# A change to a kernel

A Trainium2 kernel in raw Bass. Each change is traced through the code before it is run; then its result is given, and at the end why.

## The inputs

From the reference program:

~~~python
D_MODEL = 2048
BATCH = 1
SEQ = 512
DEPTH = 2
DEC_BATCH = 1
DEC_SEQ = 64
PAST_LEN = 512
CHUNK = 64
Q_BLOCK = 128
N_A_LAYERS = DEPTH // 2
N_B_LAYERS = DEPTH - N_A_LAYERS
FOX_HEADS = 16
FOX_HEAD_DIM = D_MODEL // FOX_HEADS
FOX_WIDTH = FOX_HEADS * FOX_HEAD_DIM
FOX_IN = 4 * FOX_WIDTH + FOX_HEADS
FOX_FORGET_BIAS = 3.0
MLA_HEADS = 16
Q_LORA_RANK = 512
KV_LORA_RANK = 512
QK_NOPE_DIM = 128
QK_ROPE_DIM = 64
V_HEAD_DIM = 128
MLA_WIDTH = MLA_HEADS * V_HEAD_DIM
MLA_IN = Q_LORA_RANK + MLA_WIDTH
MLA_SCALE = (QK_NOPE_DIM + QK_ROPE_DIM) ** -0.5
FOX_SCALE = FOX_HEAD_DIM ** -0.5
ROPE_THETA = 10000.0
NORM_EPS = 1e-6
NEG_INF = -1e30
kernel_name = 'yoco_fox_mla_streaming_encoder'
~~~

The reference program's inputs, by name, type and shape:

~~~text
x_prompt: float32 [1, 512, 2048]
x_sample: float32 [1, 64, 2048]
cache_fox_k: float32 [1, 1, 512, 16, 128]
cache_fox_v: float32 [1, 1, 512, 16, 128]
cache_fox_logf: float32 [1, 1, 512, 16]
cache_mla_ckv: float32 [1, 512, 512]
cache_mla_krope: float32 [1, 512, 64]
fox_norm_g: float32 [1, 2048]
fox_w_in: float32 [1, 2048, 8208]
fox_b_f: float32 [1, 16]
fox_q_norm_g: float32 [1, 128]
fox_k_norm_g: float32 [1, 128]
fox_w_out: float32 [1, 2048, 2048]
kv_norm_g: float32 [2048]
mla_w_dkv: float32 [2048, 576]
mla_ckv_norm_g: float32 [512]
mla_krope_norm_g: float32 [64]
mla_w_ukv: float32 [512, 16, 256]
mla_knope_norm_g: float32 [128]
mla_norm_g: float32 [1, 2048]
mla_w_in: float32 [1, 2048, 2560]
mla_qa_norm_g: float32 [1, 512]
mla_w_uq: float32 [1, 512, 16, 192]
mla_qnope_norm_g: float32 [1, 128]
mla_qrope_norm_g: float32 [1, 64]
mla_w_out: float32 [1, 2048, 2048]
~~~

## The kernel

This version passes the check below. Parts that the changes do not touch are left out, as marked.

~~~python
from contextlib import ExitStack
import numpy as np
import concourse.bass as bass
from concourse import mybir
F32 = mybir.dt.float32
F32R = mybir.dt.float32r
BF16 = mybir.dt.bfloat16
ALU = mybir.AluOpType
ACT = mybir.ActivationFunctionType
AX = mybir.AxisListType
P = 128
D_MODEL, SEQ, NEW, PAST = 2048, 512, 64, 512
HEADS, HD = 16, 128
LAT, ROPE = 512, 64
# ... lines 15 to 23 left out
SM = NT
KT = D_MODEL // P
LT = LAT // P
UK = 2
RAW_FOX = 2
TIME = SEQ + PAST + NEW
SAMP = PAST + NEW
BR = HD + ROPE
class Sig:
    def __init__(self, sem, per=1, unit=1, credit=0, ahead=0):
        self.sem, self.per, self.unit, self.credit, self.ahead = sem, per, unit, credit, ahead
# ... lines 35 to 44 left out
        return eng.matmul(out, x, ident, start=True, stop=True)
    return eng.transpose(out, x, ident)
def steps(eng, n, body):
    body(0, n == 1)
    if n > 2:
        with eng.Fori(1, n - 1) as i:
            body(i, False)
    if n > 1:
        body(n - 1, True)
class Core:
    def __init__(self, nc, ctx, dram):
        self.nc, self.ctx, self.dram = nc, ctx, dram
        self.base = (nc.sbuf_base + 63) // 64 * 64
        self.limit = nc.sbuf_usable_end
        self.X = self.base
        self.Y = self.X + 73728
        self.W = self.Y + 40960
        self.bank = [ctx.enter_context(nc.psum_tensor(f"bank{b}", [P, 512], F32)) for b in range(8)]
        self.used = []
# ... lines 64 to 75 left out
    def sem(self, name, per=1, unit=1, credit=0, ahead=0):
# ... lines 77 to 88 left out
class Gemm:
    def __init__(self, c, tag, src, steps_, units, kk, n, raw, act, gain, place, slots=2, wplace=None):
        self.slots = slots
        self.c, self.src, self.steps, self.units, self.kk, self.n, self.raws = c, src, steps_, units, kk, n, raw
        self.hi, self.lo, self.smp = act
        self.gain = gain
        assert units % raw == 0 or raw >= units * steps_
        self.raw = [place(f"{tag}_raw{i}", [P, kk, n]) for i in range(raw)]
        place = wplace or place
        self.whi = [place(f"{tag}_whi{i}", [P, kk, n], F32R) for i in range(slots)]
        self.wlo = [place(f"{tag}_wlo{i}", [P, kk, n], F32R) for i in range(slots)]
        self.arrived = [c.sem(f"{tag}_arrived{i}", units // raw, 16) for i in range(raw)]
        self.w_hi = c.sem(f"{tag}_w_hi", units)
        self.w_lo = c.sem(f"{tag}_w_lo", units)
        self.used = c.sem(f"{tag}_used", units)
        self.done = c.sem(f"{tag}_done", NT)
    def load(self, eng, h, u):
        self.w_lo.wait(eng, h, u - self.raws + 1)
        eng.dma_start(self.raw[u % self.raws][:], self.src[h, u]).then_inc(self.arrived[u % self.raws].sem, 16)
# ... lines 108 to 110 left out
        raw, hi = self.raw[u % self.raws], self.whi[u % self.slots]
# ... lines 112 to 120 left out
        raw, hi, lo = self.raw[u % self.raws], self.whi[u % self.slots], self.wlo[u % self.slots]
# ... lines 122 to 130 left out
    def multiply(self, eng, h, u, t):
        out = self.c.bank[t][:, 0:self.n]
        whi, wlo = self.whi[u % self.slots], self.wlo[u % self.slots]
        first, last = u == 0, u == self.units - 1
        for k in range(self.kk):
# ... lines 136 to 141 left out
            for i, (a, w) in enumerate(pairs):
                op = eng.matmul(out, a, w[:, k, :], start=(first and k == 0 and i == 0),
                                stop=(last and k == self.kk - 1 and i == len(pairs) - 1))
        if t == SM:
            op.then_inc(self.used.sem, 1)
        elif last:
            op.then_inc(self.done.sem, 1)
# ... lines 149 to 156 stand in the diff
        self.hi_out = c.sem(f"{tag}_hi_out")
        self.lo_out = c.sem(f"{tag}_lo_out")
    def jobs(self):
        out, last = [], {}
        for k in range(self.kt):
            out.append((self.banks[k % len(self.banks)], [k], False))
# ... lines 163 to 168 stand in the diff
        return full
    def views(self, b, ks, s):
# ... lines 171 to 173 left out
        src = self.c.bank[b][:, 0:4 * NEW].rearrange("p (k t) -> p k t", k=4)
        return src, self.smp[:, ks[0]:ks[0] + 4, 0:NEW], self.smp[:, ks[0]:ks[0] + 4, NEW:2 * NEW]
    def pe(self, eng, part=slice(None)):
        for i, b, ks, s, prev in self.jobs()[part]:
            if prev is not None:
                eng.wait_ge(self.lo_out.sem, prev + 1)
            for j, k in enumerate(ks):
                if s:
                    op = eng.transpose(self.c.bank[b][:, j * NEW:(j + 1) * NEW],
                                       self.src[0:NEW, SM, k * P:(k + 1) * P], self.ident[0:NEW, 0:NEW])
                else:
                    for t in range(NT):
                        op = eng.transpose(self.c.bank[b][:, t * P:(t + 1) * P],
                                           self.src[:, t, k * P:(k + 1) * P], self.ident[:, :])
            op.then_inc(self.turned.sem, 1)
    def act(self, eng, part=slice(None)):
        for i, b, ks, s, _ in self.jobs()[part]:
            src, hi, lo = self.views(b, ks, s)
            eng.wait_ge(self.turned.sem, i + 1)
            eng.activation(hi, src, ACT.Copy).then_inc(self.hi_out.sem, 1)
    def dve(self, eng, part=slice(None)):
        for i, b, ks, s, _ in self.jobs()[part]:
            src, hi, lo = self.views(b, ks, s)
            eng.wait_ge(self.hi_out.sem, i + 1)
            eng.tensor_tensor(lo, src, hi.bitcast(F32), ALU.subtract).then_inc(self.lo_out.sem, 1)
class Front:
# ... lines 200 to 202 left out
    def __init__(self, c, K, H, free_at):
        self.c, self.K = c, K
# ... lines 205 to 227 left out
        self.ss_mm, self.ss_out, self.root, self.rows = s("a_ss_mm"), s("a_ss_out"), s("a_root"), s("a_rows")
        self.row_mm, self.scaled = s("a_row_mm"), s("a_scaled")
        self.soft, self.logs, self.scan, self.f_neg, self.out = (s(f"a_{n}") for n in ("soft", "logs", "scan", "f_neg", "out"))
    def sp_start(self, sp, G):
        K, d = self.K, self.c.dram
# ... lines 233 to 239 left out
        sp.dma_start(K.ident[:], d["ident"]).then_inc(self.consts.sem, 16)
        for dst, name in K.loads:
            sp.dma_start(dst[:], d[name]).then_inc(self.consts.sem, 16)
        sp.dma_start(self.lf[:, SEQ:SEQ + PAST], d["cache_logf"]).then_inc(self.consts.sem, 16)
# ... lines 244 to 248 left out
    def sp_logf(self, sp):
        sp.dma_start(self.c.dram["out_logf"][:, 0:SEQ], self.lf[:, 0:SEQ]).then_inc(self.out.sem, 16)
        sp.dma_start(self.c.dram["out_logf"][:, SEQ:], self.lf[:, SEQ + PAST:]).then_inc(self.out.sem, 16)
    def pool(self, pool):
# ... lines 253 to 259 left out
        pool.tensor_tensor(self.K.rstd0[:], self.ss[:], self.half[:], ALU.pow).then_inc(self.root.sem, 1)
# ... lines 261 to 285 left out
    def dve_x(self, dve, u):
# ... lines 287 to 289 left out
        dve.tensor_tensor(self.smp[:, k, NEW:2 * NEW], self.xt[u][:, :, SEQ:], self.smp[:, k, 0:NEW].bitcast(F32),
                          ALU.subtract).then_inc(self.x_lo.sem, 1)
# ... lines 292 to 301 left out
    def dve_forget_weights(self, dve):
# ... lines 303 to 306 left out
        dve.tensor_tensor(self.wfs[:, :, 32:48], self.wf[:], self.wfs[:, :, 0:HEADS].bitcast(F32),
                          ALU.subtract).then_inc(self.wf_lo.sem, 1)
# ... lines 309 to 314 left out
    def dve_rows(self, dve):
        dve.wait_ge(self.root.sem, 1)
# ... lines 317 to 338 left out
    def dve_scan(self, dve):
        z, e, lf, F, one = self.z, self.e, self.lf, self.F, self.one
        dve.wait_ge(self.soft.sem, 2)
        dve.scalar_tensor_tensor(lf[:, 0:SEQ], z[:, 0:SEQ], 0.0, e[:, 0:SEQ], ALU.min, ALU.subtract).then_inc(self.logs.sem, 1)
        dve.scalar_tensor_tensor(lf[:, SEQ + PAST:], z[:, SEQ:], 0.0, e[:, SEQ:], ALU.min, ALU.subtract).then_inc(self.logs.sem, 1)
# ... lines 344 to 372 left out
        I = self.K.ident
# ... lines 374 to 380 left out
class Consts:
    def __init__(self, c):
# ... lines 383 to 385 left out
        self.ident = place("ident", [P, P])
# ... lines 387 to 401 left out
class FoxHead:
# ... lines 403 to 407 left out
    def __init__(self, c, K, place):
        self.c, self.K = c, K
        self.jobs = {n: (s, i) for i, (n, s) in enumerate(zip(self.NAMES, self.SLOTS))}
        self.slots = {False: dict(zip(self.NAMES, self.SLOTS)), True: dict(zip(self.NAMES, self.LAST))}
        self.raw = place("b_raw", [P, TT, 4, HD])
# ... lines 413 to 502 left out
    def act_split(self, eng, g, name):
        if name == "cache_k":
            self.ck_in.wait(eng, g, 1)
            eng.activation(self.nkhi[:, 0:PAST], self.ck[:], ACT.Copy).then_inc(self.hi_done.sem, 1)
            return
        self.wait_ready(eng, g, name)
        for src, hi, lo in self.split_views(name):
            op = eng.activation(hi, src, ACT.Copy)
        op.then_inc(self.hi_done.sem, 1)
    def dve_split(self, eng, g, name):
        self.hi_done.wait(eng, g, self.SPLITS.index(name) + 1)
        if name == "cache_k":
            eng.tensor_tensor(self.nklo[:, 0:PAST], self.ck[:], self.nkhi[:, 0:PAST].bitcast(F32),
                              ALU.subtract).then_inc(self.ck_lo.sem, 1)
            return
        for src, hi, lo in self.split_views(name):
# ... lines 519 to 532 left out
        raw = self.raw[0:NEW, SM, :, :].rearrange("p s d -> p (s d)")
# ... lines 534 to 573 left out
    def act_new_out_lo(self, eng, g):
        self.wait_ready(eng, g, "on")
        src = self.bank("on")[NEW:2 * NEW, 0:256].rearrange("p (a d) -> p a d", a=2)
        eng.activation(self.on_lo[:], src, ACT.Copy).then_inc(self.on_moved.sem, 1)
# ... lines 578 to 580 left out
    def dve_sums(self, eng, g):
        self.sq.wait(eng, g, 1)
        for n, t in ((P, slice(0, NT)), (NEW, slice(SM, TT))):
            op = eng.tensor_reduce(self.ss[0:n, 2 * t.start:2 * t.stop], self.qk2[0:n, t, :, :].rearrange("p t s d -> p (t s) d"),
                                   AX.X, ALU.add)
        op.then_inc(self.sums.sem, 1)
        self.sums.wait(eng, g, 1)
        eng.tensor_scalar(self.ss[:], self.ss[:], 1.0 / HD, EPS, ALU.mult, ALU.add).then_inc(self.var.sem, 1)
# ... lines 589 to 633 left out
    def dve_scale_gate(self, eng, g):
        self.wait_out_of(eng, g, "sb")
# ... lines 636 to 648 left out
    def dve_new_out(self, eng, g):
        self.on_moved.wait(eng, g, 1)
        src = self.bank("on")[0:NEW, 0:256].rearrange("p (a d) -> p a d", a=2)
# ... lines 652 to 656 left out
    def pe_job(self, eng, g, name):
        K, b = self.K, self.bank(name)
# ... lines 659 to 663 left out
        elif name in ("q", "k"):
            for t in range(NT):
                op = eng.transpose(b[:, t * P:(t + 1) * P], self.raw[:, t, "qk".index(name), :], K.ident[:, :])
        elif name in ("s0", "s1", "s2", "s3"):
# ... lines 668 to 674 left out
        elif name in ("sa", "sb"):
# ... lines 676 to 681 left out
        elif name == "pn":
            self.wait_out_of(eng, g, "sb")
# ... lines 684 to 714 left out
def block_b(c, K, proj):
# ... lines 716 to 718 left out
    G = Gemm(c, "b", d["w_fox"], HEADS, KT // UK, UK, 512, RAW_FOX, act, K.g_fox, place)
    H = FoxHead(c, K, place)
    A = Front(c, K, H, place.cur[0])
    o_all = K.o_fox
    U, R = G.units, G.raws
    cached = "cache_k"
    zero = H.zero
    with nc.Block() as block:
        @block.sync
        def _(sp):
# ... lines 729 to 765 left out
            for u in range(proj.G.raws):
                G.w_lo.wait(sp, HEADS - 1, U - proj.G.raws + u + 1)
# ... lines 768 to 801 left out
        def _(act_):
            def body(h, last, g):
                for s in range(5 * U):
# ... lines 805 to 820 left out
                        if s == 31:
                            act_.activation(H.warm[:], K.one_col[:], ACT.Tanh)
# ... lines 823 to 829 stand in the diff
                    if g is not None:
# ... lines 831 to 836 stand in the diff
                            H.act_tanh(act_, g)
                        for name, slot in H.slots[h is None].items():
                            if slot + 1 == s:
# ... lines 840 to 843 left out
                                elif name == "sb":
# ... lines 845 to 862 left out
                    if h is not None and s >= 5 * (U - 1) + 1:
                        t = s - 5 * (U - 1) - 1
                        if t == 0 and g is None:
                            act_.wait_ge(A.root.sem, 1)
# ... lines 867 to 884 left out
        def _(dve):
# ... lines 886 to 888 left out
            def body(h, last, g):
                for s in range(5 * U):
# ... lines 891 to 898 left out
                    if g is None:
# ... lines 900 to 907 left out
                        if s == 31:
# ... lines 909 to 915 stand in the diff
                    if g is not None:
# ... lines 917 to 922 stand in the diff
                            H.dve_values(dve, g)
# ... lines 924 to 995 left out
class OutProj:
    def __init__(self, c, K, tag, w, o, act, resid, base, finish, raw, lead, gplace=None, fplace=None):
        self.c, self.o, self.act, self.resid, self.lead = c, o, act, resid, lead
        self.ahead = None
        place = c.packer(base)
        self.G = Gemm(c, tag, w, D_MODEL // 512, KT // UK, UK, 512, raw, act, None, gplace or place)
        self.res = [place(f"{tag}_res{i}", [P, TT, 512]) for i in range(2)]
        self.tmp = place(f"{tag}_tmp", [NEW, 512])
        self.hi_o, self.lo_o = c.sem(f"{tag}_hi_o"), c.sem(f"{tag}_lo_o")
        self.res_in = [c.sem(f"{tag}_res_in{i}", 2, 16) for i in range(2)]
        self.moved, self.summed, self.rows_out = c.sem(f"{tag}_moved"), c.sem(f"{tag}_summed"), c.sem(f"{tag}_rows_out", TT)
        self.finish = finish(c, K, tag, fplace or place, self.rows_out)
# ... lines 1008 to 1011 left out
    def split_hi(self, act_, u):
        hi, _, smp = self.act
        k = slice(u * UK, (u + 1) * UK)
        act_.activation(hi[:, k, :], self.o[:, k, 0:SEQ], ACT.Copy)
        act_.activation(smp[:, k, 0:NEW], self.o[:, k, SEQ:SEQ + NEW], ACT.Copy).then_inc(self.hi_o.sem, 1)
        self.G.make_hi(act_, 0, u)
# ... lines 1018 to 1023 left out
    def split_rows_lo(self, dve, u):
# ... lines 1025 to 1027 left out
        dve.tensor_tensor(lo[:, k, :], self.o[:, k, 0:SEQ], hi[:, k, :].bitcast(F32), ALU.subtract).then_inc(self.lo_o.sem, 1)
    def split_new_lo(self, dve, u):
# ... lines 1030 to 1032 left out
        dve.tensor_tensor(smp[:, k, NEW:2 * NEW], self.o[:, k, SEQ:SEQ + NEW], smp[:, k, 0:NEW].bitcast(F32),
                          ALU.subtract).then_inc(self.lo_o.sem, 1)
    def split_lo(self, dve, u):
        hi, lo, smp = self.act
        k = slice(u * UK, (u + 1) * UK)
        dve.wait_ge(self.hi_o.sem, u + 1)
        dve.tensor_tensor(lo[:, k, :], self.o[:, k, 0:SEQ], hi[:, k, :].bitcast(F32), ALU.subtract)
        dve.tensor_tensor(smp[:, k, NEW:2 * NEW], self.o[:, k, SEQ:SEQ + NEW], smp[:, k, 0:NEW].bitcast(F32),
                          ALU.subtract).then_inc(self.lo_o.sem, 1)
        self.G.make_lo(dve, 0, u)
# ... lines 1043 to 1055 left out
    def block(self):
        c, G, F, res, tmp = self.c, self.G, self.finish, self.res, self.tmp
        moved, summed, rows_out, res_in = self.moved, self.summed, self.rows_out, self.res_in
        U, N = G.units, G.steps
# ... lines 1060 to 1151 left out
class FinishC:
    def __init__(self, c, K, tag, place, rows_out):
        self.c, self.K, self.rows_out = c, K, rows_out
        self.x1 = c.at("x1", [P, TT, D_MODEL], F32, c.Y)
        self.sq = place("c_squares", [P, TT, 512])
        self.ss4, self.ss2, self.ss = place("c_ss4", [P, TT, 4]), place("c_ss2", [P, TT, 2]), place("c_ss", [P, TT])
        self.half = place("c_half", [P, TT])
        self.T = Transposer(c, "c", self.x1, K.act, K.ident, KT, banks=(5, 6), smp_banks=(7,))
        self.squared = c.sem("c_squared", TT)
        self.stored = c.sem("c_stored", 2, 16)
        self.init, self.total = c.sem("c_init"), c.sem("c_total")
# ... lines 1163 to 1175 left out
        K = self.K
# ... lines 1177 to 1196 left out
    def part(self, u):
        a = 5 * (u // 2)
        return slice(0, 0) if u >= 6 else slice(a + 2, a + 5) if u % 2 else slice(a, a + 2)
    def act_unit(self, act_, u):
        self.T.act(act_, self.part(u))
    def dve_unit(self, dve, u):
        self.T.dve(dve, self.part(u))
# ... lines 1204 to 1215 stand in the diff
    def dve_tail(self, dve, ahead):
        for u in range(1, self.EARLY + 1):
            ahead.make_lo(dve, 0, u)
            self.T.dve(dve, self.BEHIND.get(u - 1, slice(0, 0)))
    def pe_tail(self, pe, ahead):
        for u in range(self.EARLY):
# ... lines 1222 to 1227 left out
class FinishG:
    def __init__(self, c, K, tag, place, rows_out):
        self.c, self.rows_out = c, rows_out
        self.y = [place(f"y{i}", [P, TT, 512]) for i in range(2)]
        self.stored = c.sem("g_stored", 2, 16)
# ... lines 1233 to 1253 left out
class Shared:
    def __init__(self, c):
# ... lines 1256 to 1263 left out
        self.kr = (w("kr_hi", [2 * ROPE, TIME], F32R), w("kr_lo", [2 * ROPE, TIME], F32R))
        self.f_base = w.cur[0]
        self.ql = (w("ql_hi", [P, LT, SEQ], F32R), w("ql_lo", [P, LT, SEQ], F32R), w("ql_smp", [P, LT, 2 * NEW], F32R))
# ... lines 1267 to 1270 left out
def rotate(eng, dst, x, cos, sin, tmp, wait_tmp, sig):
    H = ROPE // 2
    x1, x2 = x[..., 0:H], x[..., H:ROPE]
    for i, (a, b) in enumerate(((x1, cos), (x2, sin), (x2, cos), (x1, sin))):
        op = eng.tensor_tensor(tmp[i], a, b, ALU.mult)
    op.then_inc(sig.sem, 1)
    wait_tmp(eng)
    eng.tensor_tensor(dst[..., 0:H], tmp[0], tmp[1], ALU.subtract)
    return eng.tensor_tensor(dst[..., H:ROPE], tmp[2], tmp[3], ALU.add)
class Tail:
    pass
def block_de(c, K, S, fin, Gd, Gf):
# ... lines 1283 to 1286 left out
    Gm = Gemm(c, "m", d["w_mla"], 5, KT // UK, UK, 512, 2, K.act, K.g_mla, place, wplace=wide)
# ... lines 1288 to 1291 left out
    Ge = Gemm(c, "e", d["w_uq"], HEADS // 2, LT // UK, UK, 2 * BR, 1, S.ql, K.g_qa, place)
    assert place.cur[0] <= S.late_at
    U, N = KT // UK, HEADS // 2
    place = c.packer(S.late_at + 13824)
    raw = place("d_raw", [P, TT, LAT + ROPE])
    sq = c.at("d_sq", [P, TT, LAT + ROPE], F32, S.late_at)
    ss, rstd, half = place("d_ss", [P, 2 * TT]), place("d_rstd", [P, 2 * TT]), place("d_half", [P, 2 * TT])
    kr = place("d_kr", [P, TT, ROPE])
# ... lines 1300 to 1307 left out
    e_rt, tab = place("e_rt", [P, 4, 2, TT, H2]), place("e_tab", [P, 4, 2, TT, H2])
    e_ss, e_rstd, e_half = place("e_ss", [P, 2 * M]), place("e_rstd", [P, 2 * M]), place("e_half", [P, 2 * M])
# ... lines 1310 to 1317 stand in the diff
    added = s("d_added")
    sqd, sums, var, rst = s("d_sqd"), s("d_sums"), s("d_var", 2), s("d_rst")
# ... lines 1320 to 1322 left out
    kr_t, kr_hi, kr_lo = s("d_kr_t"), s("d_kr_hi"), s("d_kr_lo")
# ... lines 1324 to 1335 left out
    tail = Tail()
    tail.gates_stored = g_out
# ... lines 1338 to 1346 left out
    def root(pool, g):
        e_var.wait(pool, g, 2)
        pool.tensor_tensor(e_rstd[:], e_ss[:], e_half[:], ALU.pow).then_inc(e_rst.sem, 1)
    def rotate_queries(pool, g):
        sc.wait(pool, g, 2)
        e_out.wait(pool, g - 1, 2)
        x = flat(e_raw[g % 2][:])[:, :, HD:]
        for i, a in enumerate((0, H2, H2, 0)):
            op = pool.tensor_tensor(flat(e_rt[:, i, :, :, :]), x[:, :, a:a + H2], flat(tab[:, i, :, :, :]), ALU.mult)
        op.then_inc(e_prods.sem, 1)
        e_prods.wait(pool, g, 1)
        o, r4 = flat(q[:])[:, :, HD:], [flat(e_rt[:, i, :, :, :]) for i in range(4)]
        pool.tensor_tensor(o[:, :, 0:H2], r4[0], r4[1], ALU.subtract)
        pool.tensor_tensor(o[:, :, H2:], r4[2], r4[3], ALU.add).then_inc(done.sem, 1)
# ... lines 1361 to 1364 left out
    def dve_sum_up(dve, g):
        e_sqd.wait(dve, g, 1)
        v = flat(e_sq[:])
        dve.tensor_reduce(e_ss[:, 0:M], v[:, :, 0:HD], AX.X, ALU.add)
        dve.tensor_reduce(e_ss[:, M:], v[:, :, HD:], AX.X, ALU.add).then_inc(e_sums.sem, 1)
        e_sums.wait(dve, g, 1)
        dve.tensor_scalar(e_ss[:, 0:M], e_ss[:, 0:M], 1.0 / HD, EPS, ALU.mult, ALU.add).then_inc(e_var.sem, 1)
        dve.tensor_scalar(e_ss[:, M:], e_ss[:, M:], 1.0 / ROPE, EPS, ALU.mult, ALU.add).then_inc(e_var.sem, 1)
    def dve_scale(dve, g):
        e_rst.wait(dve, g, 1)
        v = flat(e_raw[g % 2][:])
        x = v[:, :, HD:]
        dve.tensor_tensor(x, x, wide_to(e_rstd[:, M:], ROPE), ALU.mult).then_inc(sc.sem, 1)
        e_out.wait(dve, g - 1, 2)
        dve.tensor_tensor(flat(q[:])[:, :, 0:HD], v[:, :, 0:HD], wide_to(e_rstd[:, 0:M], HD), ALU.mult).then_inc(sc.sem, 1)
    with nc.Block() as block:
        @block.sync
        def _(sp):
# ... lines 1383 to 1388 left out
            for G, n in seq:
                for u in left(G, n):
# ... lines 1391 to 1395 left out
                    if (G, n, u) == (Gm, 0, 4):
# ... lines 1397 to 1400 left out
                        sp.dma_start(d["out_kr"][:, 0:NT, :], kr[:, 0:NT, :]).then_inc(out.sem, 16)
                        sp.dma_start(d["out_kr"][0:NEW, SM, :], kr[0:NEW, SM, :]).then_inc(out.sem, 16)
# ... lines 1403 to 1410 left out
                    if (G, n, u) == (Ge, 6, 0):
                        Gm.w_lo.wait(sp, 4, U)
# ... lines 1413 to 1420 left out
        def _(pool):
# ... lines 1422 to 1424 left out
            pool.memset(S.kr[1][:].bitcast(F32), 0.0).then_inc(init.sem, 1)
# ... lines 1426 to 1434 left out
            pool.wait_ge(Tq.lo_out.sem, len(Tq.jobs()))
# ... lines 1436 to 1444 left out
            for i, (t, a) in enumerate(((S.cos, 0), (S.sin, H2), (S.cos, H2), (S.sin, 0))):
# ... lines 1446 to 1460 stand in the diff
                if G is Ge:
# ... lines 1462 to 1473 left out
                elif G is Gd or n == 0:
                    a, w = (n * 288, 288) if G is Gd else (0, LAT)
                    if (G, n) == (Gd, 0):
# ... lines 1477 to 1483 stand in the diff
                                        scale=K.rstd1[:, t:t + 1]).then_inc(took.sem, 1)
# ... lines 1485 to 1501 left out
            for j, (G, n) in enumerate(seq):
                for u in left(G, n):
                    if u > left(G, n).start:
                        G.make_hi(act_, n, u)
                    if G is Gm and n < 2 and u == 1:
# ... lines 1507 to 1510 left out
                    if (G, n, u) == (Gm, 0, 3):
# ... lines 1512 to 1526 stand in the diff
                        act_squares(act_, n - 1)
                    if (G, n, u) == (Ge, 7, 0):
                        act_.wait_ge(pc_in.sem, 16)
                        Gm.used.wait(act_, 4, U)
# ... lines 1531 to 1536 left out
        def _(dve):
# ... lines 1538 to 1563 left out
            for j, (G, n) in enumerate(seq):
                for u in left(G, n):
                    if u > left(G, n).start:
                        G.make_lo(dve, n, u)
                    if G is Gm and n < 2 and u == 2:
                        sqd.wait(dve, n, 1)
# ... lines 1570 to 1575 stand in the diff
                            x = raw[:, t, 0:LAT]
                            if n == 0:
# ... lines 1578 to 1581 left out
                    if (G, n, u) == (Gm, 0, 3):
# ... lines 1583 to 1587 left out
                        rotate(dve, kr[:, :, :], raw[:, :, LAT:], S.cos[:, 0, :, :], S.sin[:, 0, :, :],
                               [rt[:, i, :, :] for i in range(4)], lambda e: e.wait_ge(prods.sem, 1), prods).then_inc(kr_done.sem, 1)
                    if (G, n, u) == (Gm, 0, 4):
                        dve.wait_ge(init.sem, 3)
# ... lines 1592 to 1606 stand in the diff
                        dve_scale(dve, 2 * n - 3)
                    if G is Ge and n % 2 and u == 1:
                        dve_sum_up(dve, n - 1)
                    if (G, n, u) == (Ge, 7, 0):
                        dve.wait_ge(past_hi.sem, 2)
                        dve.tensor_tensor(S.pc[1][:], pc[:], S.pc[0][:].bitcast(F32), ALU.subtract).then_inc(past_lo.sem, 1)
# ... lines 1613 to 1622 stand in the diff
                last, m = seq[j - 1] if j else (None, 0)
                for u in left(G, n):
                    G.w_lo.wait(pe, n, u + 1)
                    if (G, n, u) == (Ge, 0, 0):
                        pe.wait_ge(Tq.lo_out.sem, len(Tq.jobs()))
                    for t in range(TT):
                        if u == 0 and last is Ge:
                            e_took.wait(pe, m, t + 1) if t < SM else e_took_smp.wait(pe, m, 1)
                        elif u == 0 and last is Gm and m:
                            gated.wait(pe, m - 1, t + 1)
                        elif u == 0 and last:
                            took.wait(pe, j - 1, t + 1) if t < SM else took_smp.wait(pe, j - 1, 1)
# ... lines 1635 to 1651 stand in the diff
             "p3", "T5", "pn", "p2", "p1", "T6", "on", "p0", "g", "T7", "ont", "qn", "qr", "o"]
    NEXT = ("qn", "qr")
    FINAL = ["kp", (0, 0), (0, 1), "s3", "ka", (0, 2), "s2", "new", (0, 3), "s1", "s0", (0, 4), "sa", "sb", (1, 0), (1, 1),
             "p3", (1, 2), "pn", "p2", "p1", (1, 3), (1, 4), (2, 0), "on", "p0", (2, 1), "g", (2, 2), "ont", (2, 3), (2, 4),
             (3, 0), "o", *((u, t) for u in range(3, KT // UK) for t in range(TT) if (u, t) != (3, 0))]
    JOBS = [n for n in ORDER if n[0] != "T"]
    SPLITS = ["kp", "ka", "new", "p3", "pn", "p2", "p1", "p0", "qn", "qr"]
    HALF = [slice(0, NT), slice(NT, 2 * NT + 1)]
    KV = 2 * NT + 1
    def __init__(self, c, K, S, G, xplace):
        self.c, self.K, self.S = c, K, S
        self.G = G
# ... lines 1664 to 1698 left out
        self.use = [sum(1 for i in range(len(self.JOBS)) if i % 3 == b) for b in range(3)]
# ... lines 1700 to 1767 left out
    def pe_tile(self, eng, h, tau, par):
        S, G = self.S, self.G
        whi, wlo = G.whi[par], G.wlo[par]
        bank = self.c.bank[tau // 2]
# ... lines 1772 to 1790 left out
        K, S, b, v = self.K, self.S, self.bank(name), self.v_own[par]
# ... lines 1792 to 1796 left out
        I = K.ident
# ... lines 1798 to 1807 left out
        elif name in ("kp", "ka"):
# ... lines 1809 to 1811 left out
        elif name in ("s0", "s1", "s2", "s3"):
# ... lines 1813 to 1819 left out
        elif name in ("sa", "sb"):
# ... lines 1821 to 1853 left out
    def act_job(self, eng, g, name, dst):
# ... lines 1855 to 1859 left out
        elif name in self.SPLITS:
# ... lines 1861 to 1869 left out
        elif name == "on":
            self.wait_ready(eng, g, name)
            src = self.bank(name)[NEW:2 * NEW, 0:256].rearrange("p (a d) -> p a d", a=2)
            eng.activation(self.on_lo[:], src, ACT.Copy).then_inc(self.on_moved.sem, 1)
# ... lines 1874 to 1903 left out
        G = self.G
# ... lines 1905 to 1908 left out
    def dve_weights(self, eng, h, par):
        G = self.G
        G.w_hi.wait(eng, h, 1)
        eng.tensor_tensor(G.wlo[par][:], G.raw[0][:], G.whi[par][:].bitcast(F32), ALU.subtract).then_inc(G.w_lo.sem, 1)
    def value_views(self, b, par):
# ... lines 1914 to 1916 left out
        src = self.c.bank[b][:, :].rearrange("p (t n) -> p t n", t=2)[:, :, HD:]
        return src, v[:, t:t + 2, 0, :], v[:, t:t + 2, 1, :]
    def act_values(self, eng, h, b, par):
        src, hi, _ = self.value_views(b, par)
        op = eng.activation(hi, src, ACT.Copy)
        op.then_inc(self.v_hi.sem, 1)
    def dve_job(self, eng, g, name, dst):
# ... lines 1924 to 1929 left out
        elif name in ("sa", "sb"):
# ... lines 1931 to 1946 left out
        elif name == "on":
            self.on_moved.wait(eng, g, 1)
            src = b[0:NEW, 0:256].rearrange("p (a d) -> p a d", a=2)
# ... lines 1950 to 1954 left out
    def dve_scale_gate(self, eng, g):
        self.wait_out_of(eng, g, "sb")
# ... lines 1957 to 1970 left out
    def dve_sums(self, eng, h, half):
        a, z = self.HALF[half].start, self.HALF[half].stop
        self.squared.wait(eng, h, half + 1)
        eng.tensor_scalar(self.ss[:, a:z], self.ss[:, a:z], 1.0 / HD, EPS, ALU.mult, ALU.add).then_inc(self.var.sem, 1)
    def dve_keys(self, eng, h, half):
        self.rst.wait(eng, h, half + 1)
        for t in range(self.HALF[half].start, self.HALF[half].stop):
            n = P if t < 2 * NT else NEW
            src = self.c.bank[t // 2][:, (t % 2) * 256:(t % 2) * 256 + HD] if t < 2 * NT else self.kv_new[:, 0:HD]
            op = eng.scalar_tensor_tensor(self.k[0:n, t, :], src, self.rstd[0:n, t:t + 1], self.S.gkn[0:n, :], ALU.mult, ALU.mult)
        op.then_inc(self.keys.sem, 1)
    def dve_values(self, eng, h, b, par):
        self.v_hi.wait(eng, h, b + 1)
        src, hi, lo = self.value_views(b, par)
        eng.tensor_tensor(lo, src, hi.bitcast(F32), ALU.subtract).then_inc(self.v_lo.sem, 1)
def block_f(c, K, S, G, tail):
# ... lines 1987 to 1989 left out
    H = MlaHead(c, K, S, G, xplace)
# ... lines 1991 to 1995 left out
    proj = OutProj(c, K, "g", d["w_out2"], o_all, act, d["x1"], S.f_base, FinishG, raw=2, lead=KT // UK,
# ... lines 1997 to 2002 stand in the diff
            def load_q(g):
                if started(g):
                    H.wait_ready(sp, g - 1, "new")
                sp.dma_start(H.q[:], d["queries"][g]).then_inc(H.q_in.sem, 16)
            def load_gate(g):
                if started(g):
                    H.wait_ready(sp, g - 1, "ont")
                cols = bass.ds(g * HD, HD) if not isinstance(g, int) else slice(g * HD, (g + 1) * HD)
# ... lines 2011 to 2021 stand in the diff
            G.w_lo.wait(sp, HEADS - 1, 1)
            for u in range(G2.raws):
                G2.load(sp, 0, u)
            load_q(HEADS - 1)
            load_gate(HEADS - 1)
            for u in range(U):
                proj.load_next(sp, 0, u)
            H.wait_ready(sp, HEADS - 1, "o")
            proj.load_res(sp, 0)
        @block.gpsimd
        def _(pool):
            pool.memset(H.ss[:], 1.0).then_inc(H.zero.sem, 1)
            pool.memset(H.rs[:], 1.0).then_inc(H.zero.sem, 1)
            pool.memset(H.half[:], -0.5).then_inc(H.zero.sem, 1)
# ... lines 2036 to 2049 stand in the diff
                for name in H.ORDER if h is not None else H.FINAL:
                    if isinstance(name, tuple):
                        u, t = name
                        if t == 2 and u + 1 < U - 1:
                            proj.split_hi(act_, u + 1)
                        if (u, t) == (U - 3, 2):
                            H.wait_out_of(act_, g, "o")
                            proj.split_rows_hi(act_, U - 1)
# ... lines 2058 to 2081 left out
                    if h is not None:
                        if name == "kp" and not last:
                            H.act_weights(act_, h + 1, 1 - par)
                        if name == "sb":
                            if g is not None:
                                H.wait_out_of(act_, g - 1, "o")
# ... lines 2088 to 2094 stand in the diff
            act_.wait_ge(H.zero.sem, 1)
            body(0, False, None, 0)
            act_.wait_ge(H.zero.sem, 7)
            with act_.Fori(0, HEADS // 2 - 1) as pair:
                body(pair * 2 + 1, False, pair * 2, 1)
                body(pair * 2 + 2, False, pair * 2 + 1, 0)
# ... lines 2101 to 2103 left out
        def _(dve):
            for bank_free in H.free:
                bank_free.grant(dve)
            def body(h, last, g, par):
# ... lines 2108 to 2114 stand in the diff
                            proj.split_new_lo(dve, U - 1)
                        if (u, t) == (U - 2, 2):
# ... lines 2117 to 2128 left out
                    elif name == "T8" and h is not None:
                        H.dve_new(dve, h)
# ... lines 2131 to 2158 stand in the diff
            body(None, True, HEADS - 1, 0)
        @block.tensor
        def _(pe):
            def body(h, last, g, par):
                for name in H.ORDER if h is not None else H.FINAL:
                    if isinstance(name, tuple):
                        u, t = name
                        if u == 0:
                            H.v_lo.wait(pe, g, t + 1)
                        proj.multiply(pe, u, t)
                    elif name in H.NEXT:
                        if h is not None:
                            H.pe_job(pe, h - 1, name, par)
                    elif name[0] != "T":
                        if g is not None:
                            H.pe_job(pe, g, name, 1 - par)
                    elif h is not None:
                        H.pe_tile(pe, h, int(name[1]), par)
# ... lines 2177 to 2184 left out
def program(nc, dram):
    with ExitStack() as ctx:
        c = Core(nc, ctx, dram)
        K = Consts(c)
        proj = OutProj(c, K, "c", dram["w_out1"], K.o_fox, K.act, dram["x"], c.W, FinishC, raw=RAW_FOX, lead=KT // UK)
# ... lines 2190 to 2192 left out
        S = Shared(c)
        Gd = Gemm(c, "d", dram["w_dkv"], 2, KT // UK, UK, 288, 2, K.act, K.g_kv, c.packer(S.late_at))
        proj.ahead = Gd
# ... lines 2196 to 2199 left out
        tail = block_de(c, K, S, proj.finish, Gd, Gf)
# ... lines 2201 to 2265 left out
def kernel(**inputs):
# ... lines 2267 to 2270 left out
    dram = {n: nc.dram_tensor(n, list(v.shape), F32, kind="ExternalInput").ap() for n, v in arrays.items()}
    dram.update({n: nc.dram_tensor(n, s, F32, kind="ExternalOutput").ap() for n, s in OUTS.items()})
    dram.update({n: nc.dram_tensor(n, s, F32, kind="Internal").ap() for n, s in SCRATCH.items()})
# ... lines 2274 to 2282 left out
~~~

## The check

Each version is built for the chip and then run in the instruction-level simulator with its race detector on. The run must end, and the outputs must be finite and agree with the reference within bounds. A version can fail by a data race, a semaphore race, a deadlock, NaN or inf, wrong values, a read of memory that it has not written, or a refusal by the build. The simulator fills memory that was never written with NaN and refuses most reads of bytes that still belong to an earlier tile. The race detector takes semaphore waits and drains, with what follows from them, as order. Queue order serves between TensorE's matmuls and transposes, except in the row-tile case below; on another engine it does not order a compute instruction's write after an earlier compute instruction's read, whatever the distance. It also counts as data races, when nothing orders them, two engines on one PSUM bank and 32-partition quadrant, reads included; two matmuls from different row tiles of one tiling mode into one bank and quadrant; and two Pool instructions in which different Q7 cores both read or both write the same 16 partitions, the cores being counted from each operand's start partition. A wait on an engine's compute instruction covers its earlier compute instructions. Most reads of SBUF or PSUM bytes last written under another tensor's name are refused, padding included.

## Change 1, to the kernel above

~~~diff
--- before.py
+++ after.py
@@ -149,8 +149,8 @@
 def three(hi_a, lo_a, hi_b, lo_b):
     return [(hi_a, hi_b), (hi_a, lo_b), (lo_a, hi_b)]
 class Transposer:
-    def __init__(self, c, tag, src, act, ident, kt, banks=(0, 1, 2, 3), smp_banks=(4, 5)):
-        self.banks, self.smp_banks = banks, smp_banks
+    def __init__(self, c, tag, src, act, ident, kt, banks=(0, 1, 2, 3), smp_banks=(4, 5), order=None):
+        self.banks, self.smp_banks, self.order = banks, smp_banks, order
         self.c, self.src, self.ident, self.kt = c, src, ident, kt
         self.hi, self.lo, self.smp = act
         self.turned = c.sem(f"{tag}_turned")
@@ -163,6 +163,8 @@
             if k % 4 == 3:
                 out.append((self.smp_banks[(k // 4) % len(self.smp_banks)], list(range(k - 3, k + 1)), True))
         full = []
+        if self.order:
+            out = [out[i] for i in self.order]
         for i, (b, ks, s) in enumerate(out):
             full.append((i, b, ks, s, last.get(b)))
             last[b] = i
@@ -823,7 +825,7 @@
                     if h is not None and last and s == 5 * (U - 1):
                         G.used.wait(act_, h, U - 1)
                         proj.split_hi(act_, 0)
-                    if h is None and (s == 0 or s > 5 and s % 5 == 1) and s // 5 + 1 < U - 1:
+                    if h is None and (s == 0 or s > 10 and s % 5 == 1) and s // 5 + 1 < U - 1:
                         proj.split_hi(act_, s // 5 + 1)
                     if h is None and s == 5 * (U - 2) + 1:
                         proj.G.make_hi(act_, 0, U - 1)
@@ -831,6 +833,8 @@
                         if s == 0:
                             H.act_squares(act_, g)
                             H.act_split(act_, g, cached)
+                            if h is None:
+                                proj.split_hi(act_, 2)
                         if s == 3:
                             H.act_values(act_, g)
                         if s == 4:
@@ -909,7 +913,7 @@
                             A.dve_scan(dve)
                     if h is not None and last and s == 5 * (U - 1):
                         proj.split_lo(dve, 0)
-                    if h is None and (s == 0 or s > 5 and s % 5 == 1) and s // 5 + 1 < U - 1:
+                    if h is None and (s == 0 or s > 10 and s % 5 == 1) and s // 5 + 1 < U - 1:
                         proj.split_lo(dve, s // 5 + 1)
                     if h is None and s == 5 * (U - 2) + 1:
                         proj.G.make_lo(dve, 0, U - 1)
@@ -917,6 +921,8 @@
                         if s == 0:
                             H.dve_sums(dve, g)
                             H.dve_split(dve, g, cached)
+                            if h is None:
+                                proj.split_lo(dve, 2)
                         if s == 2:
                             H.dve_norm(dve, g)
                         if s == 4:
@@ -1204,12 +1210,12 @@
     def pe_unit(self, pe, u):
         self.T.pe(pe, self.part(u))
     BEHIND = {1: slice(15, 17), 2: slice(17, 19), 3: slice(19, 20)}
-    EARLY = 6
+    EARLY = 7
     def act_tail(self, act_, ahead):
         for u in range(1, self.EARLY + 1):
             ahead.make_hi(act_, 0, u)
             self.T.act(act_, self.BEHIND.get(u - 1, slice(0, 0)))
-            if u == 4:
+            if u == 5:
                 self.act_step(act_, 3)
     def dve_ready(self, dve, n):
         pass
@@ -1310,8 +1316,10 @@
     assert place.cur[0] <= K.base, (place.cur[0], K.base)
     wide_to = lambda x, n: x.rearrange("p (m o) -> p m o", o=1).broadcast_to([P, M, n])
     flat = lambda y: y.rearrange("p h t d -> p (h t) d")
-    Tc = Transposer(c, "tc", raw, S.c, K.ident, LT, banks=(5, 6), smp_banks=(7,))
-    Tq = Transposer(c, "tq", raw, S.ql, K.ident, LT, banks=(5, 6), smp_banks=(7,))
+    Tc = Transposer(c, "tc", raw, S.c, K.ident, LT, banks=(5, 6), smp_banks=(7,), order=(0, 1, 4, 2, 3))
+    Tq = Transposer(c, "tq", raw, S.ql, K.ident, LT, banks=(5, 6), smp_banks=(7,), order=(0, 1, 4, 2, 3))
+    halves = {6: slice(0, 3), 7: slice(3, 5)}
+    kr_at = {6: (slice(SEQ + PAST, TIME), c.bank[7][0:ROPE, 4 * NEW:5 * NEW]), 7: (slice(0, SEQ), c.bank[7][0:ROPE, 0:SEQ])}
     s = c.sem
     init, loads, pc_in = s("d_init"), s("d_loads", unit=16), s("d_pc_in")
     took, took_lo, took_smp = s("d_took", NT), s("d_took_lo"), s("d_took_smp")
@@ -1446,15 +1454,10 @@
                 gain = S.gqr[:, a:a + H2].rearrange("p (o d) -> p o d", o=1).broadcast_to([P, M, H2])
                 pool.tensor_tensor(flat(tab[:, i, :, :, :]), flat(t[:]), gain, ALU.mult).then_inc(e_init.sem, 1)
             pool.wait_ge(e_init.sem, N_INIT)
-            for g in range(N - 1):
+            for g in range(N - 2):
                 root(pool, g)
-                if g < N - 2:
-                    rotate_queries(pool, g)
-            def begin(pool):
-                rotate_queries(pool, N - 2)
-                root(pool, N - 1)
-            tail.pool_begin = begin
-            tail.pool_end = lambda pool: rotate_queries(pool, N - 1)
+                rotate_queries(pool, g)
+            tail.root, tail.rotate = root, rotate_queries
         @block.scalar
         def _(act_):
             def take(G, n):
@@ -1477,7 +1480,7 @@
                         act_.wait_ge(init.sem, 3)
                     if G is Gm:
                         act_.wait_ge(out.sem, 64)
-                        act_.wait_ge(kr_lo.sem, 1)
+                        act_.wait_ge(kr_lo.sem, 2)
                     for t in range(NT):
                         G.done.wait(act_, n, t + 1)
                         act_.activation(raw[:, t, a:a + w], c.bank[t][:, 0:w], ACT.Copy,
@@ -1512,15 +1515,15 @@
                         act_.wait_ge(loads.sem, 16 * n_loads)
                         act_.activation(S.kr[0][0:ROPE, SEQ:SEQ + PAST], pkr[:], ACT.Copy)
                         act_.activation(S.kr[0][ROPE:, SEQ:SEQ + PAST], pkr[:], ACT.Copy).then_inc(past_hi.sem, 1)
-                    if (G, n, u) == (Gm, 0, 6):
-                        Tc.act(act_)
-                        act_.wait_ge(kr_t.sem, 2)
+                    if (G, n) == (Gm, 0) and u in halves:
+                        Tc.act(act_, halves[u])
+                        act_.wait_ge(kr_t.sem, u - 5)
+                        cols, src = kr_at[u]
                         for r in (slice(0, ROPE), slice(ROPE, 2 * ROPE)):
-                            act_.activation(S.kr[0][r, 0:SEQ], c.bank[5][0:ROPE, 0:SEQ], ACT.Copy)
-                            op = act_.activation(S.kr[0][r, SEQ + PAST:], c.bank[6][0:ROPE, 0:NEW], ACT.Copy)
+                            op = act_.activation(S.kr[0][r, cols], src, ACT.Copy)
                         op.then_inc(kr_hi.sem, 1)
-                    if (G, n, u) == (Gm, 1, 6):
-                        Tq.act(act_)
+                    if (G, n) == (Gm, 1) and u in halves:
+                        Tq.act(act_, halves[u])
                     if G is Gm and n >= 2 and u == 1:
                         act_squares(act_, 2 * n - 3)
                     if G is Ge and n % 2 and u == 1:
@@ -1570,6 +1573,7 @@
                         if n == 0:
                             dve.tensor_reduce(ss[:, TT:], sq[:, :, LAT:], AX.X, ALU.add)
                         dve.tensor_reduce(ss[:, 0:TT], sq[:, :, 0:LAT], AX.X, ALU.add).then_inc(sums.sem, 1)
+                    if G is Gm and n < 2 and u == 3:
                         rst.wait(dve, n, 1)
                         dve.wait_ge(loads.sem, 16 * n_loads)
                         for t in range(TT):
@@ -1592,15 +1596,14 @@
                         dve.wait_ge(past_hi.sem, 1)
                         dve.tensor_tensor(S.kr[1][0:ROPE, SEQ:SEQ + PAST], pkr[:], S.kr[0][0:ROPE, SEQ:SEQ + PAST].bitcast(F32),
                                           ALU.subtract).then_inc(past_lo.sem, 1)
-                    if (G, n, u) == (Gm, 0, 6):
-                        Tc.dve(dve)
-                        dve.wait_ge(kr_hi.sem, 1)
-                        dve.tensor_tensor(S.kr[1][0:ROPE, 0:SEQ], c.bank[5][0:ROPE, 0:SEQ],
-                                          S.kr[0][0:ROPE, 0:SEQ].bitcast(F32), ALU.subtract)
-                        dve.tensor_tensor(S.kr[1][0:ROPE, SEQ + PAST:], c.bank[6][0:ROPE, 0:NEW],
-                                          S.kr[0][0:ROPE, SEQ + PAST:].bitcast(F32), ALU.subtract).then_inc(kr_lo.sem, 1)
-                    if (G, n, u) == (Gm, 1, 6):
-                        Tq.dve(dve)
+                    if (G, n) == (Gm, 0) and u in halves:
+                        Tc.dve(dve, halves[u])
+                        dve.wait_ge(kr_hi.sem, u - 5)
+                        cols, src = kr_at[u]
+                        dve.tensor_tensor(S.kr[1][0:ROPE, cols], src, S.kr[0][0:ROPE, cols].bitcast(F32),
+                                          ALU.subtract).then_inc(kr_lo.sem, 1)
+                    if (G, n) == (Gm, 1) and u in halves:
+                        Tq.dve(dve, halves[u])
                     if G is Gm and n >= 2 and u == 1:
                         dve_sum_up(dve, 2 * n - 3)
                     if G is Gm and n >= 2 and u == 3:
@@ -1613,10 +1616,9 @@
                 nxt, m = seq[j + 1] if j + 1 < len(seq) else (Gf, 0)
                 nxt.make_lo(dve, m, 0)
                 take(G, n)
-                if G is Ge and n % 2:
+                if G is Ge and n % 2 and n < N - 1:
                     dve_scale(dve, n - 1)
-            tail.dve_sums = lambda dve: dve_sum_up(dve, N - 1)
-            tail.dve_scale = lambda dve: dve_scale(dve, N - 1)
+            tail.dve_sums, tail.dve_scale = dve_sum_up, dve_scale
         @block.tensor
         def _(pe):
             for j, (G, n) in enumerate(seq):
@@ -1635,17 +1637,22 @@
                         G.multiply(pe, n, u, t)
                     if (G, n, u) == (Gm, 0, 5):
                         pe.wait_ge(normed.sem, 1)
-                        Tc.pe(pe)
-                        pe.wait_ge(Tc.lo_out.sem, len(Tc.jobs()))
                         pe.wait_ge(kr_done.sem, 1)
+                        pe.transpose(kr_at[6][1], kr[0:NEW, SM, :], K.ident[0:NEW, 0:NEW]).then_inc(kr_t.sem, 1)
+                        Tc.pe(pe, halves[6])
+                    if (G, n, u) == (Gm, 0, 6):
+                        Tc.pe(pe, halves[7])
+                        pe.wait_ge(Tc.lo_out.sem, 3)
+                        pe.wait_ge(kr_lo.sem, 1)
                         for t in range(NT):
-                            op = pe.transpose(c.bank[5][0:ROPE, t * P:(t + 1) * P], kr[:, t, :], K.ident[:, :])
+                            op = pe.transpose(c.bank[7][0:ROPE, t * P:(t + 1) * P], kr[:, t, :], K.ident[:, :])
                         op.then_inc(kr_t.sem, 1)
-                        pe.transpose(c.bank[6][0:ROPE, 0:NEW], kr[0:NEW, SM, :], K.ident[0:NEW, 0:NEW]).then_inc(kr_t.sem, 1)
                     if (G, n, u) == (Gm, 1, 5):
                         pe.wait_ge(normed.sem, 2)
-                        pe.wait_ge(kr_lo.sem, 1)
-                        Tq.pe(pe)
+                        pe.wait_ge(kr_lo.sem, 2)
+                        Tq.pe(pe, halves[6])
+                    if (G, n, u) == (Gm, 1, 6):
+                        Tq.pe(pe, halves[7])
     return tail
 class MlaHead:
     ORDER = ["kp", "T0", "T1", "s3", "ka", "T2", "s2", "new", "T3", "s1", "s0", "T8", "sa", "sb", "T4",
@@ -1997,6 +2004,7 @@
                    gplace=lambda name, shape, dt=F32: c.at(name, shape, dt, next(homes)), fplace=c.packer(c.X + 36864))
     G2, U = proj.G, KT // UK
     started = lambda g: not isinstance(g, int) or g > 0
+    LAST_TWO = (HEADS // 2 - 2, HEADS // 2 - 1)
     with nc.Block() as block:
         @block.sync
         def _(sp):
@@ -2011,11 +2019,14 @@
                 for q, t in ((P, slice(0, NT)), (NEW, slice(SM, TT))):
                     sp.dma_start(H.gate[0:q, t, :], d["gates"][0:q, t, cols]).then_inc(H.g_in.sem, 16)
             G.load(sp, 1, 0)
-            tail.sp(sp, HEADS // 2 - 2)
             load_q(0)
-            tail.sp(sp, HEADS // 2 - 1)
             load_gate(0)
-            with sp.Fori(1, HEADS - 1) as h:
+            for h in (1, 2):
+                G.load(sp, h + 1, 0)
+                load_q(h)
+                tail.sp(sp, LAST_TWO[h - 1])
+                load_gate(h)
+            with sp.Fori(3, HEADS - 1) as h:
                 G.load(sp, h + 1, 0)
                 load_q(h)
                 load_gate(h)
@@ -2036,14 +2047,18 @@
             for x in (H.ptn[:], H.v_past[:, NT, :, :], H.pt[NT - 1][0][:], H.pt[NT - 1][1][:]):
                 pool.memset(x.bitcast(F32), 0.0).then_inc(H.zero.sem, 1)
             pool.wait_ge(H.zero.sem, 7)
-            tail.pool_begin(pool)
-            def body(h, last):
+            tail.root(pool, LAST_TWO[0])
+            def body(h):
                 for half, t in enumerate(H.HALF):
                     H.var.wait(pool, h, half + 1)
                     pool.tensor_tensor(H.rstd[:, t], H.ss[:, t], H.half[:, t], ALU.pow).then_inc(H.rst.sem, 1)
-                if isinstance(h, int) and h == 0:
-                    tail.pool_end(pool)
-            steps(pool, HEADS, body)
+            body(0)
+            tail.rotate(pool, LAST_TWO[0])
+            tail.root(pool, LAST_TWO[1])
+            body(1)
+            tail.rotate(pool, LAST_TWO[1])
+            with pool.Fori(2, HEADS) as h:
+                body(h)
         @block.scalar
         def _(act_):
             def body(h, last, g, par):
@@ -2088,7 +2103,7 @@
                             H.keys.wait(act_, h, 1)
                             for b in (0, 1):
                                 H.act_values(act_, h, b, par)
-                        if name == "sb" and last:
+                        if name == "p1" and last:
                             G.done.wait(act_, h - 1, NT)
                             proj.split_hi(act_, 0)
             tail.act(act_)
@@ -2108,7 +2123,7 @@
                 for name in H.ORDER if h is not None else H.FINAL:
                     if isinstance(name, tuple):
                         u, t = name
-                        if t == 2 and u + 1 < U - 1:
+                        if t == (2 if u else 3) and u + 1 < U - 1:
                             proj.split_lo(dve, u + 1)
                         if (u, t) == (U - 3, 2):
                             proj.split_rows_lo(dve, U - 1)
@@ -2131,28 +2146,33 @@
                     if h is not None:
                         if name == "s0":
                             H.dve_sums(dve, h, 0)
-                            if g is None:
-                                tail.dve_scale(dve)
                         if name == "sb":
                             H.dve_keys(dve, h, 0)
+                            if g is None:
+                                tail.dve_scale(dve, LAST_TWO[0])
                         if name == "s3" and not last:
                             H.dve_weights(dve, h + 1, 1 - par)
                         if name == "p1":
                             for b in (0, 1):
                                 H.dve_values(dve, h, b, par)
+                        if name == "T7":
+                            H.dve_sums(dve, h, 1)
+                            if g is None:
+                                tail.dve_sums(dve, LAST_TWO[1])
+                            elif isinstance(g, int) and g == 0:
+                                tail.dve_scale(dve, LAST_TWO[1])
                             if last:
                                 H.new_done.wait(dve, h, 1)
                                 proj.split_lo(dve, 0)
-                        if name == "T7":
-                            H.dve_sums(dve, h, 1)
                     if g is not None and name == "kp":
                         H.dve_keys(dve, g, 1)
                         for b in (2, 3, 4):
                             H.dve_values(dve, g, b, 1 - par)
-            tail.dve_sums(dve)
             dve.wait_ge(H.zero.sem, 7)
             body(0, False, None, 0)
-            with dve.Fori(0, HEADS // 2 - 1) as pair:
+            body(1, False, 0, 1)
+            body(2, False, 1, 0)
+            with dve.Fori(1, HEADS // 2 - 1) as pair:
                 body(pair * 2 + 1, False, pair * 2, 1)
                 body(pair * 2 + 2, False, pair * 2 + 1, 0)
             body(HEADS - 1, True, HEADS - 2, 1)
~~~

### Trace

1. Hunks in order.
- `Transposer`: new `order`, which permutes `out` before `last` is formed.
- block_b, ACT and DVE: unit 2 of `split_hi`/`split_lo` moves from s == 6 to s == 0.
- `FinishC`: `EARLY` 6 to 7, `act_step(act_, 3)` at u == 5.
- block_de setup: `Tc`, `Tq` with order (0,1,4,2,3), `halves`, and `kr_at`, which puts both key transposes in bank 7.
- Pool in block_de: `root` and `rotate_queries` stop after g = 5.
- ACT, DVE, PE in block_de: the transposes are split over u = 6 and 7 on ACT and DVE, over u = 5 and 6 on PE; kr_lo is now counted to 2; the norm part of DVE moves to u == 3; `dve_scale(6)` leaves.
- block_f: SP order of `tail.sp`, Pool peels heads 0 and 1, ACT `split_hi(0)` moves to "p1", DVE splits move, `dve_scale(6)`/`dve_sums(7)`/`dve_scale(7)` take new places, and DVE peels bodies 1 and 2.

2. `Transposer` order. For kt = 4, banks (5,6), smp (7): `out` is k0 in 5, k1 in 6, k2 in 5, k3 in 6, samples in 7. Permuted: i=0 k0/5, i=1 k1/6, i=2 samples/7, i=3 k2/5 with prev 0, i=4 k3/6 with prev 1. `enumerate` runs after the permutation, so `turned`, `hi_out` and `lo_out` count consistently. Slices (0,3) and (3,5) cover all five. Other transposers pass None and stay unchanged.

3. Block_b, unit 2. The old test gave s=0 unit 1, s=6 unit 2, s=11 unit 3. The new one gives s=0 unit 1, s=0 unit 2 through the added call, s=11 unit 3. Each unit occurs once and in the same order on both engines, so hi_o values match. Unit 2 reads `o` of heads 4 and 5, long finished by then. No fault appears there.

4. `EARLY` = 7: the loops run u = 1..7 for the making and 0..6 for PE, out of 8 units. What `left` starts from is left out. BEHIND keys 1 to 3 are met at u = 2 to 4, before `act_step` at 5. Nothing printed breaks.

5. The norm part on DVE at u == 3: `rst.wait(dve, n, 1)` now stands one unit later, and PE asks for `normed` only after u = 5. DVE reaches u = 3 with `make_lo` of unit 3, which needs no result from PE beyond slot release. No cycle.

6. Key transposes, PE side. After (Gm,0,5): wait normed 1, kr_done 1; transpose `kr[0:NEW, SM, :]` into bank 7 [0:64, 256:320], kr_t = 1; then `Tc.pe` jobs 0, 1, 2. Job 2 writes bank 7 columns 0:256. Both writes are TensorE transposes in queue order, on separate columns, and a flag clears bits, not data. The later [64,512] transposes into bank 7 follow `pe.wait_ge(Tc.lo_out.sem, 3)` and `pe.wait_ge(kr_lo.sem, 1)`, so both readers of the first use are finished. PE is guarded.

7. Key transposes, ACT against DVE at u = 6. ACT runs `Tc.act(act_, halves[6])`:
- turned >= 1, read bank 5, hi_out = 1;
- turned >= 2, read bank 6, hi_out = 2;
- turned >= 3, read bank 7 columns 0:256, hi_out = 3.

Then `act_.wait_ge(kr_t.sem, 1)`, already met since that transpose precedes job 2 in PE's queue. Two activations follow, reading `c.bank[7][0:ROPE, 256:320]`, partitions 0 to 63.
DVE runs `Tc.dve(dve, halves[6])`; its third job waits hi_out >= 3 and reads `self.c.bank[b][:, 0:4 * NEW]` with b = 7, all 128 partitions.
Question: does anything order DVE's third job against ACT's two key copies? ACT waits on turned and kr_t only, both incremented by PE. No ACT wait names lo_out. DVE waits for kr_hi only after its third job. Both accesses are released together by hi_out reaching 3, and both touch bank 7 in quadrants 0 and 1.
The Trainium skill, page "PSUM — Partial Sum Buffer", states that ScalarE and VectorE on one bank and quadrant at once collide even when both read and the columns are disjoint. The stated check counts it too. This is an unordered pair.

8. Did the removed code have this pair? There PE waited for all five lo_out before the key transposes, and ACT waited kr_t >= 2, so DVE had left the banks before ACT read the keys. The removed `pe.wait_ge(Tc.lo_out.sem, len(Tc.jobs()))` was what ordered them. The new `lo_out >= 3` guards only the second key transpose.

9. At u = 7: jobs 3 and 4 use banks 5 and 6; ACT then waits kr_t >= 2 and reads bank 7 while DVE may still be on bank 6. DVE reads bank 7 after kr_hi >= 2, after ACT's copies. Clean. `Tq` waits kr_lo >= 2 and has no key copies, so the pair of step 7 does not recur there.

10. Block_f tail. `root(6)`, then DVE in body 0: `dve_scale(6)` at "sb" waits e_rst of 6, and `dve_sums(7)` at "T7" overwrites e_ss after that wait, so Pool's read is finished. `root(7)` overwrites e_rstd only after e_var of 7, which follows `dve_scale(6)` on DVE. `dve_scale(7)` in body 1 waits for store 6; SP issues it after `load_q(1)`, which needs only "new" of head 0, earlier in ORDER than T7. `load_gate(1)` needs "ont" but comes after that store. No cycle. Where H's buffers lie against e_raw and q is left out.

11. Last-head splits. ACT `split_hi(0)` at "p1" precedes DVE's `split_lo(0)` at "T7". In FINAL, DVE unit 1 goes at (0,3) after ACT's at (0,2), and PE needs it only at (1,0). Both hold.

12. Weighing. The semaphore order and the block_f moves hold in the printed lines. The fault is in block_de at (Gm, 0, 6): ACT's copies of the new key rows and DVE's low-part subtraction for the samples both read bank 7, quadrants 0 and 1, with no order. The pair follows directly from one increment releasing both engines, and it comes well before block_f. The forecast is a data race of the PSUM bank kind.

Verdict before the run: it fails with a data race (chance of passing: 5 in 100).

### Result

The version failed with a data race.

~~~text
PsumBankConflict: PSUM bank conflict (core 0): DVE READ(bank7) and the earlier Activation READ(bank7) both use PSUM bank 7, partitions 0-31, and nothing orders them: the earlier instruction is Activation instruction #988 and engine DVE is only synchronized with Activation instructions through #986.
Prior Instruction I-4900 : ACT Activation out=[dt.float32r@kr_hi_2974_set+70656:[[1088, 64], [1, 64]]] in=[dt.float32@bank7_set+256:[[512, 64], [1, 64]], 0, 1, 0] func=ActivationFunctionType.Copy  update:S[d_kr_hi]++1
Current Instruction I-5382 : DVE TensorTensor wait:S[tc_hi_out]>=3 out=[dt.float32r@c_smp_2964_set+64:[[512, 128], [128, 4], [1, 64]]] in=[dt.float32@bank7_set:[[512, 128], [1, 256]], dt.float32@c_smp_2964_set:[[512, 128], [128, 4], [1, 64]]] op=AluOpType.subtract  update:S[tc_lo_out]++1
~~~

## Trying a fix

Step 7 found it: the earlier Activation #988 is the key copy from bank7+256, I-5382 the third Tc subtraction. DVE has followed Activation only through #986. ACT must wait for lo_out 3 before copying; PE's identical wait guards only the later key transposes.

~~~diff
--- before.py
+++ after.py
@@ -1519,4 +1519,5 @@
                         Tc.act(act_, halves[u])
                         act_.wait_ge(kr_t.sem, u - 5)
+                        act_.wait_ge(Tc.lo_out.sem, 3)
                         cols, src = kr_at[u]
                         for r in (slice(0, ROPE), slice(ROPE, 2 * ROPE)):
~~~

The third subtraction now ends before either key copy reads bank 7. It needs only hi_out 3, which ACT raises before the new wait, so no cycle appears; later lo_out increments follow the counted ones on DVE. At u = 7 the wait is already met through PE and kr_t. The remaining risk is a fault in the moved block_f work that the early stop hid, since several buffer places there are left out. Chance of passing: 73 in 100.

The patched version passed the check.

The run confirms that ordering ACT's key copies after DVE's sample subtraction ends the conflict; the patched version was not run on a chip. The patch cures the fault and keeps the split transposes. Besides the forbidden overlap on bank 7, it also bars ACT's key copies from overlapping DVE's first two subtractions, on banks 5 and 6, which was allowed. ACT's wait is one way to order the pair, not the only one: holding DVE's third subtraction back until kr_hi reaches 1 would order it as well. At u = 7 the added wait is redundant, as the forecast says. No hunk in block_f was tested alone.

## Why change 1 failed

The rule, from the check, is that two engines on one PSUM bank and quadrant conflict unless ordered, reads included. Before the change, PE's removed wait for all five lo_out before the key transposes, together with ACT's wait for kr_t 2, supplied that order on banks 5 and 6, where the keys then lay, as step 8 says.

A chip is exposed too: the PSUM page reports read against read collisions raising error 1004 and mostly returning wrong data when the accesses overlap. This kernel was not run there.

The trace in hindsight. The forecast was right. Step 7 decided it, and the message names its pair.

Step 7's "Both accesses are released together by hi_out reaching 3" is false, and step 12 repeats it as "one increment releasing both engines". That count releases DVE alone; ACT reaches its copies in queue order, with its kr_t wait for 1 already met. The missing order is unaffected.

The patched version's run finds no fault in the block_b, `EARLY` and block_f moves of steps 3, 4, 10 and 11, which the repair leaves alone. Step 4 left the start of `left` open and step 10 the placement of H's buffers, both because the lines are left out.

To carry over. When small results are packed into free columns of a PSUM bank that ScalarE and VectorE drain in turn, check that every access to that bank and quadrant, read or write, is ordered against every access there by another engine. Disjoint columns do not help, and a removed TensorE wait may have been the only order.
